# A change to a kernel

A Trainium2 kernel in raw Bass. Each change is traced through the code before it is run; then its result is given, and at the end why.

## The inputs

From the reference program:

~~~python
D_MODEL = 1024
BATCH = 1
SEQ = 512
DEPTH = 1
N_META = 16
SSM_WIDTH = D_MODEL // 2
SSM_GROUP = 16
SSM_GROUPS = SSM_WIDTH // SSM_GROUP
SSM_STATE = 64
MLSTM_WIDTH = D_MODEL // 2
MLSTM_HEADS = 4
MLSTM_HEAD_DIM = MLSTM_WIDTH // MLSTM_HEADS
MLSTM_CHUNK = 64
QK_CONV = 4
FFN_DIM = 2816
FFN_CONV = 3
NORM_EPS = 1e-6
PAD_LOG_INPUT_GATE = -1e4
IN_WIDTHS = (SSM_WIDTH, MLSTM_WIDTH, MLSTM_WIDTH, MLSTM_WIDTH, MLSTM_WIDTH, MLSTM_HEADS, MLSTM_HEADS, D_MODEL, D_MODEL)
IN_SPLITS = tuple(int(s) for s in np.cumsum(IN_WIDTHS)[:-1])
N_IN = int(sum(IN_WIDTHS))
HEAD_DIM = 64
N_HEADS = D_MODEL // HEAD_DIM
N_MOBA = N_HEADS // 4
N_FOX = (N_HEADS - N_MOBA) // 2
N_DIL = N_HEADS - N_MOBA - N_FOX
N_ALIBI = N_MOBA + N_DIL
MOBA_BLOCK = 256
MOBA_TOPK = 3
MOBA_QCHUNK = 32
FOX_QBLOCK = 128
DIL_PAIRS = ((128, 1), (512, 4), (2048, 16))
DIL_BLOCK = 128
D_FF = 4 * D_MODEL
QKV_COLS = 3 * D_MODEL
FOX_GATE_COLS = N_FOX * HEAD_DIM
W_MOBA = N_MOBA * HEAD_DIM
EPS = 1e-6
def setup_inputs(seed=0):
    out = dict(first_inputs(seed))
    for name, value in second_inputs(seed + 1).items():
        if name != "x":
            out[name + "_2"] = value
    return out
def setup_inputs(seed=0):
    import zlib
    import numpy as np
    out = dict(_drawn_inputs(seed))
    spreads = {}
    factors = {'g_mix_post': 3.292,
     'ssm_lambda_re': 8.0,
     'b_qk_conv': 4.444,
     'g_head_norm': 3.896,
     'g_ffn_pre': 3.214,
     'g_ffn_post': 4.757,
     'b_ffn_conv': 4.746,
     'attn_norm_2': 5.109,
     'b_forget_2': 3.489,
     'q_gain_2': 8.0,
     'k_gain_2': 8.0,
     'out_gain_2': 6.346,
     'mlp_norm_2': 4.356}
    for name, (base, spread) in spreads.items():
        noise = np.random.default_rng([zlib.crc32(name.encode()), seed]).standard_normal(out[name].shape)
        drawn = base * np.exp(spread * noise) if base else spread * noise
        out[name] = __import__('jax').numpy.asarray(drawn.astype(out[name].dtype))
    for name, factor in factors.items():
        out[name] = (out[name] * factor).astype(out[name].dtype)
    return out
~~~

## The kernel

This version passes the check below. Parts that the changes do not touch are left out, as marked.

~~~python
import math
from contextlib import contextmanager
import concourse.bass as bass
import numpy as np
from concourse import mybir
P = 128
D_MODEL = 1024
KT = D_MODEL // P
SEQ, META = 512, 16
T1 = SEQ + META
HALF = T1 // 2
T0 = 12
TW = T1 - T0
TH = TW // 2
SSM_W, SSM_GROUP, SSM_STATE = 512, 16, 64
PAIRS = SSM_W // SSM_GROUP // 2
CT = SSM_W // P
STEP = 4
CHUNKS = T1 // STEP
SEG = CHUNKS // 2
HEADS1 = 4
FFN_TILES = 2816 // P
HEADS2, HD = 16, 64
# ... lines 24 to 29 stand in the diff
PRE, POST = (0, 2, 4, 5), (1, 3)
GROUPS = ((0, 2), (2, 5), (5, 8))
# ... lines 32 to 39 left out
BANK_DONE = (4, 1, 4, 2)
# ... lines 41 to 43 left out
U_U, U_GATES, U_Q, U_K, U_V, U_O, U_GA = 0, 4, 5, 9, 13, 17, 21
U_GLU = U_GA + 16
U_MERGE = U_GLU + 2
U_OUT = U_MERGE + KT
# ... lines 48 to 56 stand in the diff
MLP_CHUNKS = 4
UNITS = U_MLP + MLP_CHUNKS * 2 * KT
_COLS = [("g_mix_pre", 8), ("g_mix_post", 8), ("g_ffn_pre", 8), ("g_ffn_post", 8), ("b_qk", 8), ("w_qk", 32),
         ("g_head", 4), ("ssm_d", 4), ("attn_norm", 8), ("mlp_norm", 8), ("out_gain", 8), ("q_gain", 8),
         ("k_gain", 8), ("ffn_conv", 4 * FFN_TILES), ("lam_re", PAIRS), ("lam_im", PAIRS), ("log_dt", PAIRS),
         ("b_i", 1), ("b_f", 1), ("b_forget", 1)]
COL, _at = {}, 0
for _name, _n in _COLS:
# ... lines 65 to 74 stand in the diff
    return U_QK2 + 1 + j if j else U_G0
def unit_width(s):
    return 32 * KT if s == U_F2 else P * KA if U_OA <= s < U_OB else 2 * P * KB if U_OB <= s < U_MLP else 1024
class Order:
    def __init__(self, eng, steps):
        self.eng, self.steps, self.n, self.shift, self.last = eng, steps, {}, {}, None
    def value(self, sem):
        v = self.n.get(sem.name, 0)
        for x in self.shift.get(sem.name, []):
            v = x + v
        return v
    def do(self, ins, sem=None):
        sem = sem or self.steps
        ins.then_inc(sem, 1)
        self.n[sem.name] = self.n.get(sem.name, 0) + 1
        self.last = (sem, self.value(sem))
    def fence(self):
        if self.last is not None:
            self.eng.wait_ge(*self.last)
    @contextmanager
    def loop(self, trips, per_trip):
        before = dict(self.n)
# ... lines 97 to 101 left out
        for sem, k in per_trip.items():
# ... lines 103 to 110 left out
def build(nc, w_units, x_t, cols_in, consts_in, sel_in, ssm_b_in, ssm_c_in, alibi_in, dil_in, out):
# ... lines 112 to 119 left out
        at = place[0]
        place[0] += size
        return at
    def at(name, shape, where, dt=fp32):
        return nc.alloc_sbuf_tensor_at(name, [P] + shape, dt, offset=where)
    raw = fixed("w_raw", [RING, 1024])
    whi = fixed("w_hi", [RING, 1024], f32r)
    wlo = fixed("w_lo", [RING, 1024], f32r)
    tile528 = KT * T1 * 4
    Zx = region(tile528)
    HX = place[0]
# ... lines 131 to 133 left out
    sq = [fixed(f"sq{j}", [T1]) for j in range(2)]
    acc = fixed("acc", [T1])
    rs = fixed("rs", [T1])
    consts = fixed("consts", [5, P])
    ident, ones, blk64, mask_st, mask_qk = (consts[:, j, :] for j in range(5))
    sel = fixed("sel", [4, P])
    cols = fixed("cols", [N_COLS])
    small = fixed("small", [500])
    rows = fixed("rows", [T1])
    Zu = region(4 * T1 * 4)
    Zv = region(5 * 512 * 4)
    R = region(16 * T1 * 4 + 3 * 4 * T1 * 4)
# ... lines 146 to 182 left out
    RA = R + (128 - R) % 256
    fahi = at("ffn_hi", [KT, SEQ], RA, f32r)
    falo = at("ffn_lo", [KT, SEQ], RA + 16384, f32r)
    sq0 = [at(f"first_sq{j}", [T1], Zu + 2112 * j) for j in range(4)] + [sq[0], sq[1], rows, rs]
    sqp = [at(f"tile_sq{j}", [T1], R + 2112 * j) for j in range(KT)]
# ... lines 188 to 191 left out
    h2hi = at("h2_hi", [KT, SEQ], HX, f32r)
    h2lo = at("h2_lo", [KT, SEQ], HX + 4 * KT * SEQ, f32r)
    V = at("v2_tok", [4, D_MODEL], R)
    sgf = at("fox_gate", [3, SEQ], R + 16384)
    qa = [at(f"q_pair{j}", [SEQ], R + 22528 + 2048 * j) for j in range(2)]
    ka = [at(f"k_pair{j}", [SEQ], R + 26624 + 2048 * j) for j in range(2)]
    kbias = at("key_bias", [SEQ], R + 30720)
    kbr = at("key_bias_r", [SEQ], R + 32768, f32r)
# ... lines 200 to 206 stand in the diff
    grow, gyr = (at(f"group_row{j}", [SEQ], Zv + 5120 + 2048 * j) for j in range(2))
    ydhi = at("y_dil_hi", [KB, SEQ], RA, f32r)
    ydlo = at("y_dil_lo", [KB, SEQ], RA + 2048 * KB, f32r)
    fox = [at(f"fox{j}", [SEQ], Zu + 4096 + 2048 * j) for j in range(2)]
    gacc, gsq, gtmp = dil, fox[1], fox[0]
# ... lines 212 to 218 stand in the diff
    rl = [at(f"relu{j}", [SEQ], R + 33024 + 2048 * j) for j in range(2)]
    r2 = [at(f"relu_sq{j}", [SEQ], R + 37120 + 2048 * j) for j in range(2)]
    ot = [at(f"out_tile{j}", [SEQ], R + 41216 + 2048 * j) for j in range(2)]
    PS = nc.alloc_psum_tensor("ps", [P, 8, 512], fp32)
    sems = {}
    def sem(name):
        if name not in sems:
            sems[name] = nc.alloc_semaphore(name)
        return sems[name]
    raw_in = [sem(f"raw_in{j}") for j in range(RING)]
    hi_ready, lo_ready = sem("hi_ready"), sem("lo_ready")
    unit_done, evacuated = sem("unit_done"), sem("evacuated")
    act_steps, dve_steps, pool_steps = sem("act_steps"), sem("dve_steps"), sem("pool_steps")
    SLOTS = ("t", "f", "s", "c", "e1", "e2", "th", "k", "ca", "rho", "dt", "phi", "cm1", "sphi", "den", "em1", "cphi",
             "r", "nr", "ni", "r2", "p2r", "p2i", "ar", "r4", "zr", "zi", "p4r", "p4i")
    def sm(name):
        j = PAIRS * SLOTS.index("ni" if name == "ai" else name)
        return small[:, j:j + PAIRS]
# ... lines 237 to 243 stand in the diff
        return cols[p0:p1, COL[name] + j:COL[name] + j + n]
# ... lines 245 to 250 left out
    def f32(t):
        return t.bitcast(fp32)
# ... lines 253 to 255 left out
    S_LEN = [T1 - P * j for j in range(5)]
    QB = [(0, 0), (2, 0), (0, 128), (1, 0)]
    T_ORDER = (1, 3, 0, 2)
    KEYS_AT = [(0, 0), (1, 0), (2, 0), (1, 384)]
    block = nc.Block()
    with block as block:
# ... lines 262 to 294 left out
        def _(act):
            A = Order(act, act_steps)
            dn = nc.scalar
            def split_hi(s, r=0):
                if isinstance(r, int) and s + r >= UNITS:
                    return
                act.wait_ge(raw_in[s % RING], r * 4 + 16 * (s // RING + 1))
                if s >= RING:
                    act.wait_ge(unit_done, r + (s - RING + 1))
                w = unit_width(s)
                A.do(dn.activation(whi[:, s % RING, 0:w], raw[:, s % RING, 0:w], ACT.Copy), hi_ready)
            def post_square(norm, m, src):
                if m == 0:
                    act.wait_ge(sem("rs_ready"), norm)
# ... lines 309 to 325 left out
                    act.wait_ge(sem("rs_ready"), norm)
# ... lines 327 to 367 left out
                act.wait_ge(sem("log_abs"), 1)
                A.do(dn.activation(sq[1][0:4, :], sq[1][0:4, :], ACT.Exp))
                A.fence()
                A.do(dn.activation(sq[1][0:4, :], sq[1][0:4, :], ACT.Ln, bias=1.0), sem("log_ln"))
# ... lines 372 to 377 left out
                    act.wait_ge(sem("zeros"), 5)
# ... lines 379 to 439 left out
            for n in range(U_GLU):
# ... lines 441 to 478 left out
                    act.wait_ge(sem("zeros"), 6)
# ... lines 480 to 494 left out
                    act.wait_ge(sem("zeros"), 7)
# ... lines 496 to 512 left out
                if n in CONV_AT:
# ... lines 514 to 522 stand in the diff
                A.do(dn.activation(sq[m % 2][:, T0:T1], view, ACT.Sigmoid), evacuated if m % 2 else sem("glu_sg"))
            for m in range(CT):
                act.wait_ge(sem("ya2_pre"), m + 1)
                A.do(dn.activation(yahi[:, m, T0:T1], ya[:, m, T0:T1], ACT.Copy), sem("ya2_hi"))
# ... lines 527 to 602 left out
            act.wait_ge(evacuated, U_V2)
            half_square(3, SEQ, 1, ysum[:, KT - 1, SEQ // 2:SEQ])
            half_rsqrt(3, SEQ, 1)
            for m in range(KT):
                act.wait_ge(sem("x2_ready"), m + 1)
                A.do(dn.activation(h2hi[:, m, 0:SEQ], x[:, m, META:T1], ACT.Identity, scale=col("attn_norm", m)), sem("h3_hi"))
# ... lines 609 to 642 stand in the diff
                    act.wait_ge(sem("aug_ready"), 2 * (i - 1) + w + 1)
                A.do(dn.activation(sq[w][:, 0:SEQ], qr[w][:, :], ACT.Square), sem("qsq_ready"))
            def qk_rsqrt(i, w):
                act.wait_ge(sem("qms_ready"), 2 * i + w + 1)
                A.do(dn.activation((acc, rows)[w][:, 0:SEQ], sq[w][:, 0:SEQ], ACT.Abs_reciprocal_sqrt), sem("qrs_ready"))
            def exps(i, hh):
                h = 2 * i + hh
                b = 2 + 3 * hh
# ... lines 651 to 659 stand in the diff
            def pt_copy(i, hh):
# ... lines 661 to 663 left out
                A.do(dn.activation(Pb[hh][:, 0:2, :], PS[:, b:b + 2, :], ACT.Copy), sem("pt_act"))
            def group_square(m):
                g = [a <= m < b for a, b in GROUPS].index(True)
                first = m == GROUPS[g][0]
# ... lines 668 to 737 left out
            split_hi(U_OB + 1)
            for j in range(KB):
# ... lines 740 to 752 stand in the diff
                p = f % 2
                split_hi(s + LOOK, r)
                act.wait_ge(unit_done, r + (s + 1))
# ... lines 756 to 758 left out
                A.do(dn.activation(mahi[:, bass.ds(rfl + fl, 1), :].rearrange("p a b -> p (a b)")
                                   if not isinstance(rfl, int) else mahi[:, fl, :], r2[p][:, :], ACT.Copy), sem("ma_hi"))
# ... lines 761 to 776 left out
        def _(dve):
# ... lines 778 to 780 left out
            def split_lo(s, r=0):
                if isinstance(r, int) and s + r >= UNITS:
                    return
                dve.wait_ge(hi_ready, r + (s + 1))
                if isinstance(r, int) and s == U_F2:
                    tt(wf[:, :].rearrange("p (a b) -> p a b", a=KT), raw[:, s % RING, 0:32 * KT].rearrange("p (a b) -> p a b", a=KT),
                       col("attn_norm", 0, KT).unsqueeze(2).to_broadcast([P, KT, 32]), M, lo_ready)
                    return
                w = unit_width(s)
                Dv.do(v.tensor_tensor(wlo[:, s % RING, 0:w], raw[:, s % RING, 0:w], f32(whi[:, s % RING, 0:w]), ALU.subtract),
                      lo_ready)
            def tt(o, a, b, op, s=None):
                Dv.do(v.tensor_tensor(o, a, b, op), s)
            def ts(o, a, s1, s2, op0, op1=None, s=None):
                if op1 is None:
                    Dv.do(v.tensor_scalar(o, a, s1, None, op0), s)
                else:
                    Dv.do(v.tensor_scalar(o, a, s1, s2, op0, op1), s)
            def stt(o, a, sc, b, op0, op1, s=None):
                Dv.do(v.scalar_tensor_tensor(out=o, in0=a, scalar=sc, in1=b, op0=op0, op1=op1), s)
# ... lines 801 to 807 stand in the diff
                if u is not None:
                    split_lo(u + 3)
                if u is not None:
                    split_lo(u + 4)
                dve.wait_ge(sem("rsqrt_ready"), norm + 1)
                newton_sums(sums, sum_weight(norm), shape(acc), shape(sq[0]), shape(rs), sem("rs_ready"))
                Dv.fence()
# ... lines 815 to 820 left out
                newton_sums(PS[:, 4 + hf, 0:n // 2], D_MODEL, acc[:, c], sq[0][:, c], rs[:, c], sem("rs_ready") if hf else None)
# ... lines 822 to 920 left out
            def wide(name):
                return sm(name).unsqueeze(2).to_broadcast([P, PAIRS, 16])
# ... lines 923 to 941 left out
                dve.wait_ge(sem("log_z"), 1)
                stt(sq[1][0:4, :], acc[0:4, :], -1.0, acc[0:4, :], M, ALU.min, sem("log_abs"))
# ... lines 944 to 946 left out
                dve.wait_ge(sem("log_ln"), 1)
# ... lines 948 to 1124 left out
            with Dv.loop(2, {lo_ready: 4, evacuated: 4, sem("mg_pre"): 4, sem("mg_lo"): 4, dve_steps: 4}) as i:
                for j in range(4):
# ... lines 1127 to 1136 left out
                    tt(hlo[one].rearrange("p a b -> p (a b)"), sq[j % 2][:, T0:T1],
                       f32(hhi[one].rearrange("p a b -> p (a b)")), S_, sem("mg_lo"))
            for m in range(KT - 1):
                split_lo(U_OUT + m + LOOK)
                dve.wait_ge(unit_done, U_OUT + m + 1)
# ... lines 1142 to 1145 left out
            for hf in range(2):
                dve.wait_ge(sem("sq_half"), hf + 1)
# ... lines 1148 to 1154 stand in the diff
                tt(ysum[:, 0, 0:n], ysum[:, 0, 0:n], rs[:, 0:n], M)
                for m in range(KT):
                    Dv.fence()
                    stt(x[:, m, c0:T1], ysum[:, m, 0:n], col(gain, m), x[:, m, c0:T1], M, A_, sem(ready))
                    if m < KT - 1:
# ... lines 1160 to 1165 stand in the diff
            def ffn_mul(f, rf):
                dve.wait_ge(sem("gl_ready"), rf + (f + 1))
                Dv.fence()
                tt(tup[f % 2][:, :], tup[f % 2][:, :], cg[f % 2][:, :], M, sem("fa_pre"))
            def ffn_lo(f, rf, fl, rfl):
                dve.wait_ge(sem("fa_hi"), rf + (f + 1))
                pick = (slice(None), slice(fl, fl + 1) if isinstance(rfl, int) else bass.ds(rfl + fl, 1), slice(None))
                tt(falo[pick].rearrange("p a b -> p (a b)"), tup[f % 2][:, :],
                   f32(fahi[pick].rearrange("p a b -> p (a b)")), S_, sem("fa_lo"))
# ... lines 1175 to 1191 left out
                    dve.wait_ge(sem("fa_lo"), rf + (f - 1))
# ... lines 1193 to 1222 left out
            for hf in range(2):
                c = slice(hf * SEQ // 2, (hf + 1) * SEQ // 2)
                if hf:
                    dve.wait_ge(unit_done, U_V2)
# ... lines 1227 to 1230 left out
                if hf == 0:
# ... lines 1232 to 1268 stand in the diff
                Dv.fence()
                tt(qr[w][:, :], PS[:, n % 2, :], rs[:, 0:SEQ], M, evacuated)
# ... lines 1271 to 1277 stand in the diff
                newton(sq[w][:, 0:SEQ], (acc, rows)[w][:, 0:SEQ], qtmp[:, :], sq[w][:, 0:SEQ])
# ... lines 1279 to 1283 left out
            def maxima(i, hh):
# ... lines 1285 to 1287 left out
                    dve.wait_ge(sem("p2_ready"), 4 * (h - 1))
                for t in T_ORDER:
                    if t in (T_ORDER[0], T_ORDER[2]):
                        dve.wait_ge(sem("qk_mm"), 2 * i + 1 + T_ORDER.index(t) // 2)
                    bank, c = QB[t]
                    Dv.do(v.tensor_reduce(nm[:, 4 * hh + t:4 * hh + t + 1], PS[:, b + bank, c:c + P * (t + 1)],
                                          AX.X, ALU.max, negate=True), sem("max_ready"))
# ... lines 1295 to 1301 left out
                dve.wait_ge(sem("p2_ready"), 4 * h + 4)
# ... lines 1303 to 1319 left out
            def y_lo(m):
                dve.wait_ge(sem("y2_hi"), m + 1)
                src = sgf[:, m - FOX_TILES[0], :] if m in FOX_TILES else yT[:, m, :]
                stt(h2lo[:, m, 0:SEQ], src, col("out_gain", m), f32(h2hi[:, m, 0:SEQ]), M, S_, sem("y2_lo"))
            def out_part(m):
# ... lines 1325 to 1331 stand in the diff
            split_lo(qk_unit(0, 1) + LOOK)
# ... lines 1333 to 1338 left out
            for p in (32, 96):
                tt(kbr[p:p + 16, :], kbias[p:p + 16, :], f32(kbr[p:p + 16, :]), S_, sem("bias_lo"))
# ... lines 1341 to 1343 left out
            for i in range(1, KT):
                last = i == KT - 1
# ... lines 1346 to 1485 left out
            def tt(o, a, b, op, s=None):
                Po.do(g.tensor_tensor(o, a, b, op), s)
# ... lines 1488 to 1493 left out
                Po.do(g.memset(b_pow[j][:, :, :], 0.0), sem("zeros"))
            Po.do(g.memset(c_pow[:, :, :, :, :], 0.0), sem("zeros"))
# ... lines 1496 to 1533 left out
            Po.do(g.memset(kblk[:, :, :, :], 0.0), sem("zeros"))
            pool.wait_ge(sem("r2_mm"), 2)
            Po.do(g.memset(vs[:, 4, :], 0.0), sem("zeros"))
# ... lines 1537 to 1632 left out
        def _(pe):
            mm = nc.tensor.matmul
            def unit(s, r, xhi, xlo, outs, ready=None, base=0, blocks=None, last_of_unit=True, after=None, done=unit_done):
                blocks = blocks or [(k, k) for k in range(KT)]
                for b, (kw, kx) in enumerate(blocks):
                    if ready is not None:
                        pe.wait_ge(ready, base + kx + 1)
                    w = slice(kw * P, kw * P + P)
                    for a, (wt, xt) in enumerate(((whi, xhi), (whi, xlo), (wlo, xhi))):
                        for o, c0, n in outs:
                            ins = mm(o, wt[:, s % RING, w], xt[:, kx, c0:c0 + n], start=(b == 0 and a == 0),
                                     stop=(b == len(blocks) - 1 and a == 2))
                    if last_of_unit and b == len(blocks) - 1:
                        ins.then_inc(done, 1)
                    if after is not None:
                        after(b)
# ... lines 1649 to 1667 left out
            def four_sums(norm, n, k, src):
                sums = [(4, 0, n // 2), (5, n // 2, n // 2)] if n != SEQ else [(4, 0, SEQ)]
                pe.wait_ge(sem("tile_sq"), KT * PRE.index(norm) + k + 1)
                for b, c0, c in sums:
                    for g in range(4):
                        ins = mm(PS[32 * g:32 * g + 32, b, 0:c], ones[:, 0:32], src[k - 3 + g][:, c0:c0 + c],
                                 start=(k == 3), stop=(k == KT - 1), skip_group_check=True, tile_position=(0, 32 * g))
                if k == KT - 1:
                    ins.then_inc(sem("stat_part"), 1)
            def parts_sum(norm, n):
                pe.wait_ge(sem("part_copied"), PRE.index(norm) + 1)
                column_sums(n, sq[1], True, True).then_inc(sem("stat_mm"), 1)
            def three_units(s, outs, xhi, xlo, hi, lo, norm, n):
                begin(s)
                begin(s + 1)
                pe.wait_ge(lo_ready, s + 3)
                for k in range(KT):
                    w = slice(k * P, k * P + P)
                    pe.wait_ge(sem(hi), k + 1)
                    for q in range(3):
                        for a, wt in enumerate((whi, wlo)):
                            for o, c0, c in outs[q]:
                                mm(o, wt[:, (s + q) % RING, w], xhi[:, k, c0:c0 + c], start=(k == 0 and a == 0), stop=False)
                    if k % 4 == 3:
                        four_sums(norm, n, k, sqp)
                    pe.wait_ge(sem(lo), k + 1)
                    for q in range(3):
                        for o, c0, c in outs[q]:
                            ins = mm(o, whi[:, (s + q) % RING, w], xlo[:, k, c0:c0 + c], start=False, stop=(k == KT - 1))
                        if k == KT - 1:
                            ins.then_inc(unit_done, 1)
                parts_sum(norm, n)
            def begin(s, r=0):
                pe.wait_ge(lo_ready, r + (s + 1))
                if s >= 2:
                    pe.wait_ge(evacuated, r + (s - 1))
# ... lines 1704 to 1769 left out
                pe.wait_ge(sem("d_ready"), CT)
# ... lines 1771 to 1927 left out
            def down(s, r, xhi, xlo, o, ready=None, base=0, tiles=KT):
                begin(s, r)
                unit(s, r, xhi, xlo, [(o, 0, SEQ)], ready, base, [(k, k) for k in range(tiles)])
            s0, f0 = U_FFN, 0
            for c, tiles in enumerate(FFN_CHUNKS):
# ... lines 1933 to 1950 left out
                first = 2 if c else 4
# ... lines 1952 to 1958 left out
                with pe.Fori(0, 2) as i:
                    for j in range(4):
                        down(s0 + j, i * 4, fahi, falo, PS[:, 2 * ((s0 + j) % 2), :], sem("fa_lo") if j == 0 else None,
# ... lines 1962 to 2016 stand in the diff
            def scores(i):
                pe.wait_ge(sem("aug_ready"), 2 * i + 2)
                if i == 0:
# ... lines 2020 to 2026 stand in the diff
                    w = P * (t + 1)
# ... lines 2028 to 2040 stand in the diff
                        w = P * (t + 1)
# ... lines 2042 to 2044 left out
                    for t in ts:
                        bank, c = QB[t]
                        w = P * (t + 1)
                        for hh in range(2):
                            r = rows_of[hh]
                            ins = mm(PS[:, 2 + 3 * hh + bank, c:c + w], qa[i % 2][r, P * t:P * t + P], ka[i % 2][r, 0:w],
                                     start=False, stop=True, skip_group_check=True, tile_position=(64 * hh, 0))
                    ins.then_inc(sem("qk_mm"), 1)
            def p_transposes(i, hh):
# ... lines 2054 to 2056 left out
                for t in T_ORDER:
                    bank, c = QB[t]
                    for k in range(t + 1):
                        kb, c0 = KEYS_AT[k]
                        c1 = c0 + P * (t - k)
                        ins = nc.tensor.transpose(PS[:, b + kb, c1:c1 + P], Pb[hh][:, bank, c + P * k:c + P * k + P], ident)
                ins.then_inc(sem("pt_mm"), 1)
# ... lines 2064 to 2071 stand in the diff
                        h = 2 * i + hh
                        ins = mm(PS[HD * hh:HD * hh + HD, 5, P * k:SEQ], V[:, k, HD * h:HD * h + HD],
                                 Pb[hh][:, kb, c0:c0 + SEQ - P * k], start=(k == 0), stop=(k == 3),
                                 skip_group_check=True, tile_position=(0, HD * hh))
                ins.then_inc(sem("pv_mm"), 1)
            def group_sum(g):
                pe.wait_ge(sem("group_added"), (1, 3, 5)[g])
                mm(PS[:, 4, :], ones, gacc[:, :], start=True, stop=True).then_inc(sem("group_mm"), 1)
            def out_part(m):
                s = U_OA + m
# ... lines 2082 to 2089 stand in the diff
            qk_stat(0, 1)
            pe.wait_ge(lo_ready, gate_unit(2) + 1)
            unit(gate_unit(2), 0, h2hi, h2lo, [(PS[:, 7, :], 0, SEQ)])
            pe.wait_ge(sem("qms_ready"), 2)
            for i in range(1, KT):
                last = i == KT - 1
                if i >= 2:
                    pe.wait_ge(sem("qms_ready"), 2 * i - 1)
# ... lines 2098 to 2105 left out
                pe.wait_ge(sem("qms_ready"), 2 * i)
# ... lines 2107 to 2117 left out
            pe.wait_ge(sem("qms_ready"), 2 * KT - 1)
            out_part(0)
            values(KT - 2)
            pe.wait_ge(sem("qms_ready"), 2 * KT)
# ... lines 2122 to 2162 left out
def kernel(x, meta_tokens, g_mix_pre, g_mix_post, w_in, b_gates, ssm_lambda_re, ssm_lambda_im, ssm_b_re, ssm_b_im,
# ... lines 2164 to 2168 left out
    def unit(w, m, k0=0, n=KT):
        t = np.zeros((P, KT, P), np.float32)
        t[:, :n] = w[P * k0:P * (k0 + n), P * m:P * m + P].reshape(n, P, P).transpose(1, 0, 2)
        return t.reshape(P, KT * P)
    w1, w2 = np.asarray(w_in)[0], np.asarray(w_in_2)[0]
    c0 = SSM_W + 4 * 512
# ... lines 2175 to 2177 left out
    units = [unit(w1, m) for m in range(CT)] + [unit(gates, 0)]
# ... lines 2179 to 2187 left out
    f0 = 0
    for tiles in FFN_CHUNKS:
        for f in range(f0, f0 + tiles):
            units += [unit(wg, f), unit(wu, f)]
        units += [unit(wd, m, f0, tiles) for m in range(KT)]
# ... lines 2193 to 2201 stand in the diff
    units += [unit(wo, m, 0, KA) for m in range(KT)]
    pad = np.zeros((P, 1024 - 2 * P * KB), np.float32)
# ... lines 2204 to 2241 left out
    slopes = np.exp2(-8.0 * np.arange(1, n_alibi + 1, dtype=np.float32) / n_alibi).astype(np.float32)
    alibi = np.zeros((32, SEQ), np.float32)
    n_dil = n_alibi - N_MOBA
# ... lines 2245 to 2255 stand in the diff
            for g in range(2):
                t[g, :, k] = a.reshape(PAIRS, 2, SSM_STATE, SSM_GROUP)[:, g].transpose(1, 0, 2)
# ... lines 2258 to 2269 left out
~~~

## The check

Each version is built for the chip and then run in the instruction-level simulator with its race detector on. The run must end, and the outputs must be finite and agree with the reference within bounds. A version can fail by a data race, a semaphore race, a deadlock, NaN or inf, wrong values, a read of memory that it has not written, or a refusal by the build. The simulator fills memory that was never written with NaN and refuses most reads of bytes that still belong to an earlier tile.

## Change 1, to the kernel above

~~~diff
--- before.py
+++ after.py
@@ -24,6 +24,9 @@
 N_MOBA, N_FOX = 4, 6
 EPS = 1e-6
 NEG = -1e30
+LOG2 = 665
+LOG3 = 1054
+LOG_UNIT = math.log(2.0) / LOG2
 LOOK = 2
 FIRST = 256
 RING = 4
@@ -48,9 +51,10 @@
 U_FFN = U_OUT + KT
 FFN_CHUNKS = (8, 8, 6)
 U_V2 = U_FFN + 2 * FFN_TILES + 3 * KT
+U_G0 = U_V2 + 4
 U_F2 = U_V2 + 5
-U_G0 = U_V2 + KT + 1
-U_QK2 = U_G0 + 1
+U_QK2 = U_V2 + KT + 2
+VA_BANK, VB_BANK = (6, 7, 0, 1), (4, 5, 6, 7)
 U_OA = U_QK2 + 2 * KT + 2
 U_OB = U_OA + KT
 U_MLP = U_OB + KT // 2
@@ -65,10 +69,8 @@
     COL[_name] = _at
     _at += _n
 N_COLS = _at
-def v2_unit(j):
-    return U_V2 + j + (j >= U_F2 - U_V2)
-def v2_tile(n):
-    return n - U_V2 - (n > U_F2)
+def vb_unit(a):
+    return U_V2 + 6 + a
 def qk_unit(i, w):
     return U_QK2 + 2 * i + w + (2 if i else 0)
 def gate_unit(j):
@@ -200,7 +202,6 @@
     selr = at("pair_sel_r", [KT, P], R + 34816, f32r)
     qr = [at(f"qk_raw{j}", [SEQ], R + 38912 + 2048 * j) for j in range(2)]
     Pb = [at(f"probs{j}", [3, SEQ], R + 43008 + 6144 * j) for j in range(2)]
-    vT2 = [at(f"v2T{j}", [SEQ], R + 43008 + 2048 * j) for j in range(2)]
     qtmp = at("qk_tmp", [SEQ], R + 55296)
     yT = at("attn_out", [KT, SEQ], Z2)
     dil = at("dil", [SEQ], Zu)
@@ -212,7 +213,7 @@
     identr = at("ident_r", [P], Zv, f32r)
     maskr = at("mask_qk_r", [P], Zv + 512, f32r)
     wf = at("w_forget", [KT * 32], Zv + 9216)
-    dilr = at("dil_mask_r", [2, SEQ], Zv + 1024, f32r)
+    dilr = at("dil_mask_r", [SEQ], Zv + 1024, f32r)
     mahi = at("mlp_hi", [KT, SEQ], RA, f32r)
     malo = at("mlp_lo", [KT, SEQ], RA + 16384, f32r)
     sqm = [at(f"mlp_sq{j}", [SEQ], Z2 + 2048 * j) for j in range(KT)]
@@ -237,7 +238,8 @@
     r2c = small[:, 0:20]
     fsel = small[:, 320:320 + N_FOX]
     esel = small[:, 300:300 + KT]
-    nm, rsum, rinv = (small[:, 32 + 8 * j:40 + 8 * j] for j in range(3))
+    rcol = small[:, 100:116]
+    nm, rsum, rinv, nms = (small[:, 32 + 8 * j:40 + 8 * j] for j in range(4))
     def sum_weight(norm):
         return D_MODEL if norm == 5 else 32 * D_MODEL
     def col(name, j=0, n=1, p0=0, p1=P):
@@ -514,9 +516,10 @@
                     conv_taps(CONV_AT.index(n))
             for n in range(U_GLU, U_MERGE):
                 split_hi(n + LOOK)
-            act.wait_ge(unit_done, U_MERGE)
             for m in range(CT):
                 s = (U_GLU + m // 2) % 2
+                if m % 2 == 0:
+                    act.wait_ge(unit_done, U_GLU + m // 2 + 1)
                 view = late(s) if m % 2 == 0 else late(2 + s)
                 if m >= 2:
                     act.wait_ge(sem("ya2_pre"), m - 1)
@@ -609,34 +612,43 @@
                 kept_square(m, x[:, m, META:T1])
                 if m == 4:
                     split_hi(U_V2 + 3)
-            def v2_copy(j, r):
-                act.wait_ge(sem("v2t_mm"), r + (j + 1))
-                A.do(dn.activation(V[:, :, bass.ds((r + j) * P, P)],
-                                   PS[:, 2 + j % 2, :].rearrange("p (a b) -> p a b", a=4), ACT.Copy), sem("v2_ready"))
-            split_hi(U_V2 + 4)
+            def v2_evac(half):
+                for b, bank in enumerate(VB_BANK if half else VA_BANK):
+                    c = slice(half * SEQ, half * SEQ + SEQ)
+                    ins = dn.activation(V[:, b, c], PS[:, bank, :], ACT.Identity, scale=rcol[:, 4 * b:4 * b + 1])
+                    if half:
+                        ins.then_inc(evacuated, 2)
+                    else:
+                        A.do(ins, sem("v2_half"))
+            split_hi(U_G0)
             rsqrt(4, SEQ)
-            for n in range(U_V2 + 1, U_G0):
-                if n >= U_V2 + 3:
-                    split_hi(n + LOOK)
-                if n - 1 != U_F2:
-                    v2_copy(v2_tile(n - 1), 0)
-                if n == U_F2 + 2:
-                    act.wait_ge(sem("fox_sum"), 1)
-                    A.do(dn.activation(fox[0][0:N_FOX, :], PS[0:N_FOX, 5, :], ACT.Identity,
-                                       bias=col("b_forget", 0, 1, 0, N_FOX)), sem("log_z"))
-                if n == U_G0 - 1:
-                    act.wait_ge(sem("log_abs"), 2)
-                    A.do(dn.activation(fox[1][0:N_FOX, :], fox[1][0:N_FOX, :], ACT.Exp))
-                    A.fence()
-                    A.do(dn.activation(fox[1][0:N_FOX, :], fox[1][0:N_FOX, :], ACT.Ln, bias=1.0), sem("log_ln"))
+            split_hi(U_F2)
+            split_hi(vb_unit(0))
+            act.wait_ge(sem("rc_mm"), 1)
+            A.do(dn.activation(rcol, PS[:, 3, 0:16], ACT.Copy), sem("rc_ready"))
+            A.fence()
+            act.wait_ge(unit_done, U_V2 + 4)
+            v2_evac(0)
+            split_hi(vb_unit(1))
+            split_hi(vb_unit(2))
+            split_hi(vb_unit(3))
+            act.wait_ge(sem("fox_sum"), 1)
+            A.do(dn.activation(fox[0][0:N_FOX, :], PS[0:N_FOX, 3, :], ACT.Identity,
+                               bias=col("b_forget", 0, 1, 0, N_FOX)), sem("log_z"))
+            split_hi(U_QK2)
+            act.wait_ge(sem("log_abs"), 2)
+            A.do(dn.activation(fox[1][0:N_FOX, :], fox[1][0:N_FOX, :], ACT.Exp))
+            A.fence()
+            A.do(dn.activation(fox[1][0:N_FOX, :], fox[1][0:N_FOX, :], ACT.Ln, bias=1.0), sem("log_ln"))
             A.do(dn.activation(identr[:, :], ident, ACT.Copy), sem("masks_ready"))
             A.do(dn.activation(maskr[:, :], mask_qk, ACT.Copy), sem("masks_ready"))
             act.wait_ge(sem("dil_in"), 16)
-            A.do(dn.activation(dilr[:, 0, :], dil[:, :], ACT.Copy), sem("masks_ready"))
+            A.do(dn.activation(dilr[:, :], dil[:, :], ACT.Copy), sem("masks_ready"))
             act.wait_ge(sem("cols_made"), 2)
             A.do(dn.activation(selr[:, :, :], esel.unsqueeze(2).to_broadcast([P, KT, P]), ACT.Copy), sem("masks_ready"))
-            v2_copy(KT - 1, 0)
-            split_hi(U_G0 + LOOK)
+            split_hi(U_QK2 + 1)
+            act.wait_ge(unit_done, U_QK2)
+            v2_evac(1)
             def qk_square(i, w):
                 act.wait_ge(evacuated, qk_unit(i, w) + 1)
                 if i:
@@ -651,9 +663,19 @@
                 if i:
                     act.wait_ge(sem("pv_mm"), i)
                 for t in T_ORDER:
-                    act.wait_ge(sem("max_ready"), 4 * h + BANK_DONE[t])
                     bank, c = QB[t]
                     w = P * (t + 1)
+                    if h >= N_MOBA + N_FOX:
+                        if t in (T_ORDER[0], T_ORDER[2]):
+                            act.wait_ge(sem("max_ready"), 4 * h + (2 if t == T_ORDER[0] else 4))
+                            two_of = slice(4 * hh + t % 2, 4 * hh + 4, 2)
+                            A.do(dn.activation(nms[:, two_of], nm[:, two_of], ACT.Copy, scale=LOG_UNIT))
+                            A.fence()
+                        A.do(dn.activation(Pb[hh][:, bank, c:c + w], PS[:, b + bank, c:c + w], ACT.Exp,
+                                           bias=nms[:, 4 * hh + t:4 * hh + t + 1], scale=LOG_UNIT,
+                                           accum_out=rsum[:, 4 * hh + t:4 * hh + t + 1]), sem("p2_ready"))
+                        continue
+                    act.wait_ge(sem("max_ready"), 4 * h + BANK_DONE[t])
                     A.do(dn.activation(Pb[hh][:, bank, c:c + w], PS[:, b + bank, c:c + w], ACT.Exp,
                                        bias=nm[:, 4 * hh + t:4 * hh + t + 1],
                                        accum_out=rsum[:, 4 * hh + t:4 * hh + t + 1]), sem("p2_ready"))
@@ -740,13 +762,13 @@
                 act.wait_ge(sem("dil_scaled"), j + 1)
                 A.do(dn.activation(ydhi[:, j, :], yT[:, KA + j, :], ACT.Identity, scale=col("out_gain", KA + j)), sem("y2_hi"))
             for j in range(KT // 2):
+                split_hi(U_OB + j + LOOK)
                 act.wait_ge(sem("x3_even"), j + 1)
                 m = 2 * j
                 A.do(dn.activation(h2hi[:, m, 0:SEQ], x[:, m, META:T1], ACT.Identity, scale=col("mlp_norm", m)), sem("h4_hi"))
                 act.wait_ge(evacuated, U_OB + j + 1)
                 m = 2 * j + 1
                 A.do(dn.activation(h2hi[:, m, 0:SEQ], x[:, m, META:T1], ACT.Identity, scale=col("mlp_norm", m)), sem("h4_hi"))
-                split_hi(U_OB + j + LOOK)
                 for m in (2 * j, 2 * j + 1):
                     A.do(dn.activation(sqm[m][:, :], x[:, m, META:T1], ACT.Square), sem("tile_sq"))
             def mlp_up(s, r, f, rf, fl, rfl):
@@ -801,7 +823,7 @@
             def rstd(norm, n):
                 shape = (lambda t: two(t[:, 0:n])) if n != SEQ else (lambda t: t[:, 0:SEQ])
                 sums = PS[:, 4:6, 0:n // 2] if n != SEQ else PS[:, 4, :]
-                u = {2: U_FFN, 4: U_V2}.get(norm)
+                u = {2: U_FFN}.get(norm)
                 if norm < 5:
                     dve.wait_ge(sem("stat_part"), PRE.index(norm) + 1)
                     Dv.do(v.tensor_copy(shape(sq[1]), sums), sem("part_copied"))
@@ -1148,7 +1170,7 @@
                 Dv.do(v.tensor_copy(ysum[:, KT - 1, hf * TH:hf * TH + TH], PS[:, 2 * ((U_FFN - 1) % 2) + hf, 0:TH]),
                       evacuated if hf else None)
             half_rstd(1, TW, 1)
-            def residual(gain, n, c0, ready, hi, lo, pre, thi, tlo):
+            def residual(gain, n, c0, ready, hi, lo, pre, thi, tlo, unit=None):
                 def low(m):
                     dve.wait_ge(sem(hi), m + 1)
                     stt(tlo[:, m, 0:n], x[:, m, c0:T1], col(pre, m), f32(thi[:, m, 0:n]), M, S_, sem(lo))
@@ -1160,6 +1182,8 @@
                         tt(ysum[:, m + 1, 0:n], ysum[:, m + 1, 0:n], rs[:, 0:n], M)
                     if m:
                         low(m - 1)
+                    if m == 6 and unit is not None:
+                        split_lo(unit)
                 low(KT - 1)
             dve.wait_ge(sem("x_in0"), 32)
             residual("g_mix_post", TW, T0, "x1_ready", "h2_hi", "h2_lo", "g_ffn_pre", fhi, flo)
@@ -1232,37 +1256,33 @@
                     split_lo(U_V2 + 2)
             half_rstd(3, SEQ, 0)
             half_rstd(3, SEQ, 1)
-            residual("g_ffn_post", SEQ, META, "x2_ready", "h3_hi", "h3_lo", "attn_norm", h2hi, h2lo)
+            residual("g_ffn_post", SEQ, META, "x2_ready", "h3_hi", "h3_lo", "attn_norm", h2hi, h2lo, U_V2 + 3)
             fz, fl_ = fox[0][0:N_FOX, :], fox[1][0:N_FOX, :]
-            for n in range(U_V2, U_G0):
-                j = v2_tile(n)
-                if j == 0:
-                    rstd(4, SEQ)
-                elif n >= U_V2 + 3:
-                    split_lo(n + LOOK)
-                dve.wait_ge(unit_done, n + 1)
-                if n == U_F2:
-                    tt(fox[1][:, :], PS[:, n % 2, :], rs[:, 0:SEQ], M, evacuated)
-                    continue
-                if j >= 2:
-                    dve.wait_ge(sem("v2t_mm"), j - 1)
-                tt(vT2[j % 2][:, :], PS[:, j + 4 if j in (2, 3) else n % 2, :], rs[:, 0:SEQ], M, evacuated)
-                if n == U_F2 + 2:
-                    dve.wait_ge(sem("log_z"), 2)
-                    stt(fl_, fz, -1.0, fz, M, ALU.min, sem("log_abs"))
+            split_lo(U_G0)
+            rstd(4, SEQ)
+            split_lo(U_F2)
+            split_lo(vb_unit(0))
+            dve.wait_ge(unit_done, U_G0 + 1)
+            tt(sgf[:, 0, :], PS[:, 2, :], rs[:, 0:SEQ], M, evacuated)
+            split_lo(vb_unit(1))
+            dve.wait_ge(unit_done, U_F2 + 1)
+            tt(fox[1][:, :], PS[:, 3, :], rs[:, 0:SEQ], M, evacuated)
+            split_lo(vb_unit(2))
+            split_lo(vb_unit(3))
+            dve.wait_ge(sem("log_z"), 2)
+            stt(fl_, fz, -1.0, fz, M, ALU.min, sem("log_abs"))
+            split_lo(U_QK2)
             dve.wait_ge(sem("log_ln"), 2)
             stt(fl_, fz, 0.0, fl_, ALU.min, S_)
             Dv.fence()
             Dv.do(v.tensor_tensor_scan(fz, ones[0:N_FOX, 0:1].to_broadcast([N_FOX, SEQ]), fl_, 0.0, M, A_))
             Dv.fence()
             ts(fz, fz, -1.0, None, M, None, sem("fox_ready"))
-            split_lo(U_G0 + LOOK)
-            dve.wait_ge(sem("masks_ready"), 3)
-            tt(dilr[:, 1, :], dil[:, :], f32(dilr[:, 0, :]), S_, sem("d_ready"))
+            split_lo(U_QK2 + 1)
             def gate_evac(j):
                 n = gate_unit(j)
                 dve.wait_ge(unit_done, n + 1)
-                tt(sgf[:, j, :], PS[:, 5 + j if j else n % 2, :], rs[:, 0:SEQ], M, evacuated)
+                tt(sgf[:, j, :], PS[:, 5 + j, :], rs[:, 0:SEQ], M, evacuated)
             def qk_evac(i, w):
                 n = qk_unit(i, w)
                 dve.wait_ge(unit_done, n + 1)
@@ -1271,7 +1291,10 @@
             def qk_ms(i, w):
                 n = qk_unit(i, w)
                 dve.wait_ge(sem("qstat_mm"), 2 * i + w + 1)
-                ts(sq[w][:, 0:SEQ], PS[:, n % 2, :], (1.0, 1.0 / HD)[w], (HD * EPS, EPS)[w], M, A_, sem("qms_ready"))
+                k, e = (1.0, HD * EPS) if w == 0 else (1.0 / HD, EPS)
+                if w == 0 and 2 * i >= N_MOBA + N_FOX:
+                    k, e = k * LOG_UNIT ** 2, e * LOG_UNIT ** 2
+                ts(sq[w][:, 0:SEQ], PS[:, n % 2, :], k, e, M, A_, sem("qms_ready"))
             def qk_norm(i, w):
                 dve.wait_ge(sem("qrs_ready"), 2 * i + w + 1)
                 Dv.fence()
@@ -1325,7 +1348,7 @@
                 n = U_OA + m
                 dve.wait_ge(unit_done, n + 1)
                 tt(x[:, m, META:T1], x[:, m, META:T1], PS[:, n % 2, :], A_, evacuated)
-            gate_evac(0)
+            Dv.n[evacuated.name] += KT
             qk_evac(0, 0)
             split_lo(qk_unit(0, 0) + LOOK)
             qk_evac(0, 1)
@@ -1962,55 +1985,81 @@
                              f0, tiles)
                 f0 += tiles
                 s0 += KT
-            for j in range(KT - 1):
-                down(s0 + j, 0, fahi, falo, PS[:, 2 * ((s0 + j) % 2), :], sem("fa_lo") if j == 0 else None, f0, tiles)
+            for first in (True, False):
+                for j in range(2):
+                    s, o = s0 + j, PS[:, 2 * ((s0 + j) % 2), :]
+                    if first:
+                        begin(s)
+                    for k in range(tiles - 1) if first else (tiles - 1,):
+                        if j == 0:
+                            pe.wait_ge(sem("fa_lo"), f0 + k + 1)
+                        w = slice(k * P, k * P + P)
+                        mm(o, whi[:, s % RING, w], fahi[:, k, :], start=(k == 0), stop=False)
+                        mm(o, whi[:, s % RING, w], falo[:, k, :], start=False, stop=False)
+                        ins = mm(o, wlo[:, s % RING, w], fahi[:, k, :], start=False, stop=not first)
+                    if not first:
+                        ins.then_inc(unit_done, 1)
+            for j in range(2, KT - 1):
+                down(s0 + j, 0, fahi, falo, PS[:, 2 * ((s0 + j) % 2), :], None, f0, tiles)
             last = 2 * ((U_V2 - 1) % 2)
             last_unit(3, SEQ, U_V2 - 1, fahi, falo,
                       [(PS[:, last + hf, 0:SEQ // 2], hf * SEQ // 2, SEQ // 2) for hf in range(2)], [(k, k) for k in range(tiles)])
-            def v2_transposes(j):
-                pe.wait_ge(evacuated, v2_unit(j) + 1)
-                if j >= 2:
-                    pe.wait_ge(sem("v2_ready"), j - 1)
-                for t in range(4):
-                    ins = nc.tensor.transpose(PS[:, 2 + j % 2, P * t:P * t + P], vT2[j % 2][:, P * t:P * t + P], ident)
-                ins.then_inc(sem("v2t_mm"), 1)
             def wide(s, r=0, ready=None, norm=None):
                 begin(s, r)
                 unit(s, r, h2hi, h2lo, [(PS[:, s % 2, :], 0, SEQ)], ready,
                      after=(lambda b: tile_sum(norm, SEQ, b)) if norm else None)
-            three_units(U_V2, [[(PS[:, b, :], 0, SEQ)] for b in (U_V2 % 2, (U_V2 + 1) % 2, 6)], h2hi, h2lo, "h3_hi", "h3_lo", 4, SEQ)
-            pe.wait_ge(lo_ready, U_V2 + 4)
-            unit(U_V2 + 3, 0, h2hi, h2lo, [(PS[:, 7, :], 0, SEQ)])
-            v2_transposes(0)
-            pe.wait_ge(lo_ready, U_V2 + 5)
-            pe.wait_ge(evacuated, U_V2 + 1)
-            unit(U_V2 + 4, 0, h2hi, h2lo, [(PS[:, (U_V2 + 4) % 2, :], 0, SEQ)])
-            v2_transposes(1)
-            v2_transposes(2)
+            def v2_block(s, b, k, banks, xt, wts, last=False, free=None):
+                for t in range(4):
+                    if free is not None and t == 2:
+                        pe.wait_ge(*free)
+                    for wt in wts:
+                        ins = mm(PS[:, banks[t], :], xt[:, k, P * t:P * t + P], wt[:, s % RING, b * SEQ:b * SEQ + SEQ],
+                                 start=(k == 0 and xt is h2hi and wt is whi), stop=(k == KT - 1 and xt is h2lo))
+                if last:
+                    ins.then_inc(unit_done, 1)
+            for k in range(KT):
+                s = U_V2 + k // 2
+                if k % 2 == 0:
+                    begin(s) if k == 0 else pe.wait_ge(lo_ready, s + 1)
+                pe.wait_ge(sem("h3_hi"), k + 1)
+                v2_block(s, k % 2, k, VA_BANK, h2hi, (whi, wlo))
+                if k % 4 == 3:
+                    four_sums(4, SEQ, k, sqp)
+                pe.wait_ge(sem("h3_lo"), k + 1)
+                v2_block(s, k % 2, k, VA_BANK, h2lo, (whi,), k % 2 == 1)
+            def row_columns(b):
+                if b == 0:
+                    parts_sum(4, SEQ)
+                if b == 5:
+                    pe.wait_ge(sem("rs_ready"), 5)
+                    for t in range(4):
+                        ins = nc.tensor.transpose(PS[:, 3, 4 * t:4 * t + 4], rs[0:4, P * t:P * t + P], ident[0:4, 0:4])
+                    ins.then_inc(sem("rc_mm"), 1)
+            pe.wait_ge(lo_ready, U_G0 + 1)
+            unit(U_G0, 0, h2hi, h2lo, [(PS[:, 2, :], 0, SEQ)], after=row_columns)
             def forget_unit():
                 pe.wait_ge(lo_ready, U_F2 + 1)
-                pe.wait_ge(evacuated, U_V2 + 2)
+                pe.wait_ge(sem("rc_ready"), 1)
                 for k0 in (0, 4):
                     for c in range(4):
                         k = k0 + c
-                        ins = mm(PS[32 * c:32 * c + 32, U_F2 % 2, :], wf[:, 32 * k:32 * k + 32], x[:, k, META:T1],
+                        ins = mm(PS[32 * c:32 * c + 32, 3, :], wf[:, 32 * k:32 * k + 32], x[:, k, META:T1],
                                  start=(k0 == 0), stop=(k0 == 4), skip_group_check=True, tile_position=(0, 32 * c))
                 ins.then_inc(unit_done, 1)
             def forget_sum():
-                pe.wait_ge(evacuated, U_F2 + 1)
+                pe.wait_ge(evacuated, U_V2 + 2)
                 pe.wait_ge(sem("cols_made"), 1)
-                mm(PS[0:N_FOX, 5, :], fsel, fox[1][:, :], start=True, stop=True).then_inc(sem("fox_sum"), 1)
-            for n in range(U_F2, U_QK2):
-                if n == U_F2:
-                    forget_unit()
-                    v2_transposes(3)
-                else:
-                    wide(n)
-                if n == U_F2 + 1:
+                mm(PS[0:N_FOX, 3, :], fsel, fox[1][:, :], start=True, stop=True).then_inc(sem("fox_sum"), 1)
+            forget_unit()
+            for k in range(KT):
+                s = vb_unit(k // 2)
+                if k % 2 == 0:
+                    pe.wait_ge(lo_ready, s + 1)
+                v2_block(s, k % 2, k, VB_BANK, h2hi, (whi, wlo), False, (sem("v2_half"), 2) if k == 0 else None)
+                v2_block(s, k % 2, k, VB_BANK, h2lo, (whi,), k % 2 == 1)
+                if k == 1:
                     forget_sum()
-                    v2_transposes(4)
-                elif n > U_F2 and n <= U_G0:
-                    v2_transposes(v2_tile(n - 1))
+            pe.wait_ge(sem("v2_half"), 4)
             def qk_stat(i, w):
                 pe.wait_ge(sem("qsq_ready"), 2 * i + w + 1)
                 mm(PS[:, qk_unit(i, w) % 2, :], blk64, sq[w][:, 0:SEQ], start=True, stop=True).then_inc(sem("qstat_mm"), 1)
@@ -2020,7 +2069,6 @@
                     pe.wait_ge(evacuated, gate_unit(2) + 1)
                 pe.wait_ge(sem("bias_lo"), 2)
                 pe.wait_ge(sem("masks_ready"), 4)
-                pe.wait_ge(sem("d_ready"), CT + 1)
                 rows_of = (slice(0, 64), slice(64, 128))
                 for t in T_ORDER:
                     bank, c = QB[t]
@@ -2028,13 +2076,16 @@
                     for hh in range(2):
                         if hh and t == 0 and i:
                             pe.wait_ge(sem("attn_done"), i)
-                        if 2 * i + hh < N_MOBA + N_FOX:
+                        if 2 * i + hh < N_MOBA + N_FOX and t in (0, 2):
+                            if t == 0:
+                                mm(PS[:, 2 + 3 * hh, :].rearrange("p (a b) -> p a b", b=P)[:, 0:4:3, :], identr[:, :],
+                                   maskr[:, :].unsqueeze(1).to_broadcast([P, 2, P]), start=True, stop=True, skip_group_check=True)
+                        elif 2 * i + hh < N_MOBA + N_FOX:
                             mm(PS[:, 2 + 3 * hh + bank, c + w - P:c + w], identr[:, :], maskr[:, :], start=(t != 2), stop=True,
                                skip_group_check=True)
                         else:
-                            for k in range(2):
-                                mm(PS[:, 2 + 3 * hh + bank, c:c + w], identr[:, :], dilr[:, k, P * (3 - t):SEQ],
-                                   start=(t != 2 and k == 0), stop=True, skip_group_check=True)
+                            mm(PS[:, 2 + 3 * hh + bank, c:c + w], identr[:, :], dilr[:, P * (3 - t):SEQ], start=(t != 2), stop=True,
+                               skip_group_check=True)
                 for ts in (T_ORDER[:2], T_ORDER[2:]):
                     for t in ts:
                         bank, c = QB[t]
@@ -2064,8 +2115,6 @@
             def values(i):
                 pe.wait_ge(sem("pt_act"), 2 * i + 2)
                 pe.wait_ge(sem("pt_dve"), 2 * i + 2)
-                if i == 0:
-                    pe.wait_ge(sem("v2_ready"), KT)
                 for k in range(4):
                     kb, c0 = KEYS_AT[k]
                     for hh in range(2):
@@ -2082,8 +2131,10 @@
                 begin(s)
                 unit(s, 0, h2hi, h2lo, [(PS[:, s % 2, :], 0, SEQ)], sem("y2_lo") if m == 0 else None, 0,
                      [(k, k) for k in range(KA)])
-            wide(qk_unit(0, 0))
-            wide(qk_unit(0, 1))
+            for w in range(2):
+                pe.wait_ge(lo_ready, qk_unit(0, w) + 1)
+                unit(qk_unit(0, w), 0, h2hi, h2lo, [(PS[:, qk_unit(0, w) % 2, :], 0, SEQ)])
+            pe.wait_ge(evacuated, U_QK2 + 1)
             pe.wait_ge(lo_ready, gate_unit(1) + 1)
             unit(gate_unit(1), 0, h2hi, h2lo, [(PS[:, 6, :], 0, SEQ)])
             qk_stat(0, 0)
@@ -2193,9 +2244,10 @@
         f0 += tiles
     v0, f2 = 2 * D_MODEL, 3 * D_MODEL
     gfox = [unit(w2[:, f2 + N_FOX:], m) for m in range(3)]
-    v2 = [unit(w2[:, v0:], m) for m in range(KT)]
-    units += v2[:U_F2 - U_V2] + [np.concatenate([unit(w2[:, f2:], 0).reshape(P, KT, P)[:, :, :32].reshape(P, -1),
-                                            np.zeros((P, 1024 - 32 * KT), np.float32)], 1)] + v2[U_F2 - U_V2:] + [gfox[0]]
+    v2 = [w2[2 * P * j:2 * P * j + 2 * P, v0 + SEQ * h:v0 + SEQ * h + SEQ].reshape(2, P, SEQ).transpose(1, 0, 2).reshape(P, -1)
+          for h in range(2) for j in range(4)]
+    units += v2[:4] + [gfox[0]] + [np.concatenate([unit(w2[:, f2:], 0).reshape(P, KT, P)[:, :, :32].reshape(P, -1),
+                                               np.zeros((P, 1024 - 32 * KT), np.float32)], 1)] + v2[4:]
     for i in range(KT):
         units += [unit(w2, i), unit(w2, KT + i)] + (gfox[1:] if i == 0 else [])
     wo = np.asarray(w_out_2)[0]
@@ -2245,11 +2297,11 @@
     for h in range(N_MOBA):
         alibi[h] = slopes[n_dil + h] * np.arange(SEQ, dtype=np.float32)
     for h in range(n_dil):
-        alibi[N_MOBA + N_FOX + h] = slopes[h] * np.arange(SEQ, dtype=np.float32)
+        alibi[N_MOBA + N_FOX + h] = slopes[h] * np.arange(SEQ, dtype=np.float32) / LOG_UNIT
     alibi = np.tile(alibi, (4, 1))
     d = p + 3 * P - np.arange(SEQ)[None, :]
     count = (d >= 0) * ((d <= 128) * 1 + ((d % 4 == 0) & (d <= 512)) + ((d % 16 == 0) & (d <= 2048)))
-    dil = np.where(count > 0, np.log(np.maximum(count, 1)), NEG).astype(np.float32)
+    dil = np.choose(count, (NEG, 0.0, LOG2, LOG3)).astype(np.float32)
     def diagonal(re, im):
         t = np.zeros((2, SSM_STATE, 2, PAIRS, SSM_GROUP), np.float32)
         for k, a in enumerate((re, im)):
~~~

### Trace

1. Hunks, in the diff's order.
- Constants: `LOG2`, `LOG3`, `LOG_UNIT` are added. With `U_V2` = 55+44+24 = 123, `U_G0` becomes 127, `U_F2` 128, `vb_unit` 129..132, and `U_QK2` stays 133.
- SBUF: `vT2` is removed, `dilr` is halved, and `rcol` = small[100:116] and `nms` = small[56:64] are added.
- ACT GLU: the wait on `unit_done` is split per unit.
- ACT values: `v2_evac` uses banks `VA_BANK` and `VB_BANK`. Semaphores are `v2_half`, `rc_mm`, `rc_ready`, and `evacuated` by 2.
- ACT `exps`: scaled path for heads from 10. One `split_hi` moves earlier in the U_OB loop.
- DVE: `rstd`, `residual`, the value and forget phase, `qk_ms`, and `Dv.n`.
- PE: last FFN chunk split in two passes, `v2_block`, `row_columns`, forget matmuls in bank 3, masks.
- Host: value units, `alibi`, `dil`.

2. GLU. The wait was `unit_done >= 39`; now m=0 waits 38 and m=2 waits 39. With s=(37)%2=1, m=0,1 read late(1) and late(3), while unit 38 goes to late(0) and late(2). Can ACT's increment of `evacuated` for unit 37 stand in for unit 36's? PE's begin(38) needs 37, and begin(37) only proved 36. If ACT evacuates unit 36, its queue settles the order; if DVE does, the count could mix. The lines that evacuate U_GA units, and `late`, are left out. This stays an unproved point.

3. Last FFN chunk: s0=115, tiles=6, f0=16. First pass: unit 115 in bank 2, k=0..4, waiting `fa_lo` 17..21; then begin(116) in bank 0 waits `lo_ready` 117 and `evacuated` 115. Does that wait close a cycle? The ring gate of split 116 is `unit_done` 113, not unit 115, so it does not need the unfinished group. The second pass waits `fa_lo` 22 and increments 116 then 117. Start is set only at k=0 on the first product, the two open groups lie in different banks, and all three products appear once. Closed as far as the printed gates go.

4. First value half. begin(123) proves `evacuated` 122, but unit 122 wrote banks 0 and 1, which are in `VA_BANK`. Is it evacuated? Every block waits `h3_hi`, ACT makes that after `x2_ready`, and `residual` follows the adds of unit 122 on DVE and the statistics that need them. Ordered.
Units 123..126 complete at k=1,3,5,7. Split 126: ACT issues it at m=4 with gate `unit_done` 123, DVE at m=6 of `residual`. PE needs `lo_ready` 127 only at k=6, and DVE's `low(5)` precedes the split. No cycle. `split_hi(127)` waits 124, reached after k=1.

5. Row statistics. PE runs unit 127 in bank 2 (last used by unit 121, proved evacuated). After block 0, `parts_sum` waits `part_copied` 3. DVE has already done `split_lo(U_G0)` and copies in `rstd`; ACT is in `rsqrt`. `rs_ready` 5 follows and block 5 transposes rs[0:4] into bank 3 columns 0..15. Each transpose is [4,128] with ident [4,4], output [128,4], all 16 columns written. The column sums give every row of `rs` the same value, so column 4b holds token 128b+p. ACT waits `rc_mm`, writes `rcol`, fences, then uses it as scale. Closed by `A.fence()`.

6. Does V at R (16384 bytes) overwrite live squares `sqp`? `v2_evac(0)` waits `unit_done` 127, and that increment sits behind `four_sums` for k=7; matmuls complete in program order by the Trainium skill's TensorE page. `sqp[7]` also overlaps sgf[0], written only after 128. Closed.

7. Forget path. PE waits `lo_ready` 129 and `rc_ready` 1 before writing bank 3. DVE evacuates unit 127 (count 124) and unit 128 (125). `forget_sum` waits 125, then bank 3 again; ACT reads it after `fox_sum`. DVE overwrites `fl_` only after `log_z`, so PE's read of fox[1] is over.
Queue by queue: DVE's split 130 needs ACT's, whose gate is 127; splits 131 and 132 need 128 and 129, both available before `fox_sum`. Split 133 needs 130, reached at k=1 of the second half. ACT gives `hi_ready` for it before waiting `log_abs`. Split 134 needs 131. The chain advances.

8. Second half. Banks 4,5,6,7. Bank 4's statistics readers finished before `rs_ready` 5. For banks 6 and 7 PE waits `v2_half` 2 at t=2, and `VA_BANK` begins with 6,7. Banks 0 and 1 wait `v2_half` 4 before the first q unit. Start is given once per bank, stop on the last h2lo product. Host blocks are [P,2,512] with rows 256j+128b, matching b=k%2, s=base+k//2. Values agree.

9. `evacuated` after that: 125 plus ACT's four increments of 2 is 133. DVE's `qk_evac(0,0)` may overlap them. Can PE's wait for 134 pass with one ACT read missing? Without the last ACT increment the most is 125+6+2 = 133, since DVE's third evacuation needs gate unit 135, which PE issues after the wait. So 134 means all four reads and the first q evacuation are done. The same argument covers `qk_square(0,0)`. `Dv.n[...] += KT` restores DVE's count by 8. The removed `v2_ready` wait is covered by `v2_half` 4 and this 134.
The Trainium skill lists compute increments as 1 while the new line adds 2. Nothing printed shows the builder refusing it, so this is a residual risk.

10. Masks. View [P,4,128][:,0:4:3] names columns 0..127 and 384..511, exactly the diagonal blocks of t=0 and t=2 in bank 2+3hh. One start clears the bank; columns 128..383 are overwritten by the first product of t=2 there, by the clear-bit rule of the Trainium skill's PSUM page. For dilated heads t=0 starts and t=2 does not, with widths P*(t+1). `masks_ready` still reaches 4, and the removed `d_ready` wait went with its producer.

11. Scaled units. q statistics and epsilon carry LOG_UNIT², so q grows by 1/LOG_UNIT for pairs 5..7; alibi is divided likewise; masks are 0, 665, 1054, and 665·log2(3) = 1053.99. Exp multiplies back. `max_ready` order is t=1,3,0,2: wait 4h+2 scales columns 1,3, and wait 4h+4 scales 0,2; `A.fence()` precedes the read as bias. Reuse of `nms` is behind `pv_mm`. Small columns 56..63 and 100..115 belong to early SSM slots; other uses in the omitted lines are not shown. The count takes values 0..3, so `np.choose` is in range.

12. U_OB loop: the earlier `split_hi` waits `unit_done` U_OB+j-1, a unit that does not depend on ACT's next `h4_hi`. No cycle.

13. No printed line yields a fault. The riskiest new access is PE writing bank 6 for gate unit 135 while ACT drains banks 4..7; `pe.wait_ge(evacuated, U_QK2 + 1)` closes it by the count in step 9. Doubts left are the GLU evacuation order and the increment of 2. The forecast is a pass.

Verdict before the run: it passes the check (chance of passing: 77 in 100).

### Result

The version passed the check. It also gave the right result on a Trainium2 chip.

## Why change 1 passed

A near version failed with a data race:

~~~text
RaceCondition: Single-core race (core 0)
READ(y_sum_77) without proper synchronization with prior op WRITE(y_sum_77) which is DVE instruction #1236, but this READ is only synchronized with DVE instructions through #1234.
Prior Instruction I-4722 : DVE TensorTensor wait:S[unit_done]>=220 out=[dt.float32@y_sum_77_set:[[4224, 128], [1, 512]]] in=[dt.float32@y_sum_77_set:[[4224, 128], [1, 512]], dt.float32@ps_set+512:[[4096, 128], [1, 512]]] op=AluOpType.add  update:S[evacuated]++1
[cut]
~~~

From that version to this one:

~~~diff
--- before.py
+++ after.py
@@ -1349,4 +1349,5 @@
                 dve.wait_ge(unit_done, n + 1)
                 tt(x[:, m, META:T1], x[:, m, META:T1], PS[:, n % 2, :], A_, evacuated)
+            Dv.n[evacuated.name] += KT
             qk_evac(0, 0)
             split_lo(qk_unit(0, 0) + LOOK)
~~~

`Order.do` stores `(sem, self.value(sem))`, and `fence` waits for that value, so DVE's own count must match the whole semaphore. This change makes ACT add 4 × 2 = 8 to `evacuated` in `v2_evac(1)`, while the DVE evacuations of eight value units there disappear. `Dv.n[evacuated.name] += KT` adds those 8 before `qk_evac(0, 0)`, so DVE's first q evacuation records 125 + 8 + 1 = 134.

The near version lacks only that line. Its later fences on `evacuated` ask for 8 too few, which the semaphore can hold before the fenced instruction completes. Its message names a DVE add that waits `unit_done` >= 220, reads bank 1 and increments `evacuated`. That is unit 219, the first down unit of the last MLP chunk (163 + 48 + 8), and 219 % 2 = 1. The READ was ordered only through DVE #1234, not #1236. The reader is cut; likely it relied on a DVE fence whose value was short.

The rule, from the code and the message: a fence orders only if its value cannot be reached without the fenced instruction. The Trainium skill's VectorE page adds that DRAIN does not make a same-engine read-after-write safe. The passing version also gave the right result on the chip; the near version on a chip: not run.

The trace in hindsight. Step 9's count holds: 125 + 6 + 2 = 133 is below 134, so PE cannot pass with an ACT read missing. It says `Dv.n[...] += KT` "restores DVE's count by 8", which is true, but never follows that count into `fence`, the place where the near version broke. Step 11 is false in "665·log2(3) = 1053.99"; the value is 1054.0001, so `LOG3 = 1054` fits even better. Step 2 rested on left-out lines and stayed open; the check reported no fault there. The doubt over an increment of 2 is settled: the build and the chip run accepted it.

To carry over. When increments of a shared counting semaphore move from one engine to another, recount both the other engines' waits and the locally kept count from which the first engine builds its own completion fences.
